# A change to a kernel

A Trainium2 kernel in Tile for eight cores. Each change is traced through the code before it is run; then its result is given, and at the end why.

## The inputs

From the reference program:

~~~python
D_MODEL = 1024
BATCH = 1
SEQ = 1024
DEPTH = 1
CHUNK = 64
MEM_TOKENS = 256
SSM_WIDTH = D_MODEL // 2
SSM_GROUP_CH = 16
SSM_GROUPS = SSM_WIDTH // SSM_GROUP_CH
SSM_STATE = 64
FOX_WIDTH = D_MODEL - SSM_WIDTH
FOX_HEAD_DIM = 64
FOX_HEADS = FOX_WIDTH // FOX_HEAD_DIM
Q_BLOCK = 128
IN_PROJ_COLS = SSM_WIDTH + 3 * FOX_WIDTH + FOX_HEADS
XA_HEADS = 4
XA_HEAD_DIM = D_MODEL // XA_HEADS
FFN_HIDDEN = int(math.ceil(8 * D_MODEL / 3 / 256) * 256)
RMS_EPS = 1e-6
NEG_INF = -1e30
DT_MIN = 1e-3
DT_MAX = 1e-1
kernel_name = "hybrid_s5_fox_memxattn_block"
~~~

The reference program's inputs, by name, type and shape, before any split over the cores:

~~~text
x: bfloat16 [1, 1024, 1024]
mem: bfloat16 [1, 256, 1024]
mix_pre_g: bfloat16 [1024]
w_in: bfloat16 [1024, 2056]
ssm_a_re: bfloat16 [32, 64]
ssm_a_im: bfloat16 [32, 64]
ssm_log_dt: bfloat16 [32]
ssm_b_re: bfloat16 [32, 64, 16]
ssm_b_im: bfloat16 [32, 64, 16]
ssm_c_re: bfloat16 [32, 16, 64]
ssm_c_im: bfloat16 [32, 16, 64]
ssm_d: bfloat16 [512]
ssm_glu_w: bfloat16 [512, 512]
ssm_glu_b: bfloat16 [512]
fox_f_bias: bfloat16 [8]
ssm_out_g: bfloat16 [512]
fox_out_g: bfloat16 [512]
w_out: bfloat16 [1024, 1024]
mix_post_g: bfloat16 [1024]
xa_pre_g: bfloat16 [1024]
mem_g: bfloat16 [1024]
xa_wq: bfloat16 [1024, 1024]
xa_wkv: bfloat16 [1024, 2048]
xa_wo: bfloat16 [1024, 1024]
xa_post_g: bfloat16 [1024]
ffn_pre_g: bfloat16 [1024]
w_gate: bfloat16 [1024, 2816]
w_up: bfloat16 [1024, 2816]
w_down: bfloat16 [2816, 1024]
ffn_post_g: bfloat16 [1024]
~~~

## The kernel

This version passes the check below. Parts that the changes do not touch are left out, as marked.

~~~python
import math
from contextlib import ExitStack
import concourse.bass as bass
import concourse.tile as tile
from concourse import mybir
BF = mybir.dt.bfloat16
FH = mybir.dt.float16
F32 = mybir.dt.float32
ALU = mybir.AluOpType
ACT = mybir.ActivationFunctionType
AX = mybir.AxisListType
P = 128
TWO_PI = 6.2831845
MAGIC = 12582912.0
EPS = 1e-6
NCORES = 8
HID = 2816
def input_shard_spec():
    eight = ("core_a", "core_b", "hbm")
    four = ("core_a", "core_b")
    return {
        "mem": (None, "hbm", None),
# ... lines 23 to 34 left out
def bc(ap, axis, n):
    u = ap.unsqueeze(axis)
    shape = list(u.shape)
    shape[axis] = n
    return u.broadcast_to(shape)
def kernel(tc: tile.TileContext, ins: dict, outs: list) -> None:
    nc = tc.nc
    with nc.allow_non_contiguous_dma(reason="small parameter loads"):
        _body(tc, ins, outs)
def _body(tc, ins, outs):
    nc = tc.nc
    V, S, G, T, Y = nc.vector, nc.scalar, nc.gpsimd, nc.tensor, nc.sync
# ... lines 47 to 49 left out
    with ctx:
        per = ctx.enter_context(tc.sbuf_pool(name="per", bufs=1))
        ps = ctx.enter_context(tc.psum_pool(name="ps", bufs=1))
        def bank(shape, dt=F32, name="bk"):
            return ps.tile(shape, dt, name=name, tag="s", bufs=3)
        def mbank(shape, dt=F32, name="mb"):
            return ps.tile(shape, dt, name=name, tag="m", bufs=1)
        def wide(shape, dt=F32, name="wd"):
            return ps.tile(shape, dt, name=name, tag="w", bufs=2)
        pidS = S.partition_id()
        pidY = Y.partition_id()
        ident = per.tile([P, P], BF, name="ident")
        idh = per.tile([P, P], FH, name="idh")
        wo_all = per.tile([P, 8, 1024], BF, name="wo_all", tag="wout")
        wos = wo_all[:, 0:4]
        wof = wo_all[:, 4:8]
        glw = per.tile([64, 8, 512], BF, name="glw", tag="glw")
        mn_all = per.tile([P, 8, 2048], FH, name="mn_all", tag="mnall")
        gt = per.tile([64, 8, P], FH, name="gt")
        fx = per.tile([P, 8, 64], FH, name="fx")
        xown = per.tile([P, 1024], BF, name="xown")
        g_mpost = per.tile([P, 1024], BF, name="g_mpost")
        g_xpost = per.tile([P, 1024], BF, name="g_xpost")
        g_fpost = per.tile([P, 1024], BF, name="g_fpost")
        gains = per.tile([P, 32], F32, name="gains")
        gmem, gxa, gffn = gains[:, 0:8], gains[:, 8:16], gains[:, 16:24]
        gso, gfo = gains[:, 24:28], gains[:, 28:32]
        glb = per.tile([1, 512], BF, name="glb")
        ones = per.tile([P, P], BF, name="ones")
        mhalf = per.tile([P, 8], F32, name="mhalf")
# ... lines 80 to 83 left out
        wr = ea.tile([P, 8, 4, 64], BF, name="wr", tag="rot")
        wf = ea.tile([P, 8, 1], BF, name="wf")
        gmn = ea.tile([8, P], BF, name="gmn")
        gn = ea.tile([32, P], BF, name="gn")
        par = ea.tile([64, 136], BF, name="par")
        c_b = ea.tile([64, 2, 64], BF, name="c_b")
        row = ea.tile([1, 4], BF, name="row")
        row2 = ea.tile([1, 65], BF, name="row2")
        win = ins["w_in"].rearrange("(k p) c -> p k c", p=P)
        x = ins["x"]
        xq = []
        for i in range(4):
            xq.append(xp.tile([P, 2, 1024], BF, name=f"x{i}", offset=i * 4096))
        def load_x(i):
            Y.dma_start(out=xq[i][:],
                        in_=x[0, i * 256:(i + 1) * 256, :].rearrange("(t p) c -> p t c", p=P))
        def load_w(b):
            S.dma_start(out=wr[:, :, b], in_=win[:, :, bass.ds(pidS * 64 + b * 512, 64)])
        def rstd_of(dst, ssq, n, eps):
            w = ssq.shape[1]
            tmp = per.tile([P, w], F32, name="ms", tag="ms", bufs=4)
            G.tensor_scalar(out=tmp[:], in0=ssq, scalar1=1.0 / n, scalar2=eps,
                            op0=ALU.mult, op1=ALU.add)
            G.tensor_tensor(out=dst, in0=tmp[:], in1=mhalf[:, 0:w], op=ALU.pow)
        def rstd_of2(dst, sa, sb, eps):
            tmp = per.tile([P, 1], F32, name="ms1", tag="ms", bufs=4)
            G.tensor_scalar(out=tmp[:], in0=sa, scalar1=sb, scalar2=eps,
                            op0=ALU.add, op1=ALU.add)
            G.tensor_tensor(out=dst, in0=tmp[:], in1=mhalf[:, 0:1], op=ALU.pow)
        def early(shape, dt, name, **kw):
            return ea.tile(shape, dt, name=name, **kw)
        def t2k(name):
            return ea.tile([P, 512], F32, name=name, tag="t2k", bufs=4)
        def frac_neg(dst, src, tmp):
            V.tensor_scalar(out=tmp, in0=src, scalar1=MAGIC, scalar2=None, op0=ALU.add)
            V.scalar_tensor_tensor(out=dst, in0=tmp, scalar=MAGIC, in1=src,
                                   op0=ALU.subtract, op1=ALU.subtract)
        order = ctx.enter_context(ExitStack())
        order.enter_context(tc.manual_schedule(engines={
            mybir.EngineType.PE, mybir.EngineType.Activation, mybir.EngineType.DVE,
            mybir.EngineType.Pool}))
        load_x(0)
        load_x(1)
        Y.dma_start(out=gmn[:], in_=ins["mix_pre_g"].rearrange("(k p) -> k p", p=P))
        load_w(1)
        load_w(0)
        load_x(2)
        load_w(2)
        load_w(3)
        load_x(3)
        S.dma_start(out=wf[:], in_=win[:, :, bass.ds(pidS + 2048, 1)])
        xt = [xq[i // 2][:, i % 2] for i in range(8)]
        G.memset(ident[:], 0.0)
        G.affine_select(out=ident[:], in_=ident[:], compare_op=ALU.not_equal, fill=1.0,
                        base=0, pattern=[[-1, P]], channel_multiplier=1)
        G.dma_start(out=row[:], in_=ins["ssm_log_dt"][:].unsqueeze(0))
        G.dma_start(out=par[:, 0:4], in_=ins["ssm_a_re"].rearrange("g n -> n g"))
        G.dma_start(out=par[:, 4:8], in_=ins["ssm_a_im"].rearrange("g n -> n g"))
        G.dma_start(out=par[:, 8:72].rearrange("p (g j) -> p g j", g=4),
                    in_=ins["ssm_b_re"].rearrange("g n j -> n g j"))
        G.dma_start(out=par[:, 72:136].rearrange("p (g j) -> p g j", g=4),
                    in_=ins["ssm_b_im"].rearrange("g n j -> n g j"))
        G.dma_start(out=c_b[:, 0], in_=ins["ssm_c_re"].rearrange("g i n -> (g i) n"))
        G.dma_start(out=c_b[:, 1], in_=ins["ssm_c_im"].rearrange("g i n -> (g i) n"))
        G.dma_start(out=row2[:, 0:64], in_=ins["ssm_d"][:].unsqueeze(0))
        G.dma_start(out=row2[:, 64:65], in_=ins["fox_f_bias"][:].unsqueeze(0))
        for o, n, k in ((0, 8, "mem_g"), (8, 8, "xa_pre_g"), (16, 8, "ffn_pre_g"),
                        (24, 4, "ssm_out_g"), (28, 4, "fox_out_g")):
            Y.dma_start(out=gn[o:o + n], in_=ins[k].rearrange("(k p) -> k p", p=P))
        ssx = early([P, 8], F32, "ssx")
        rsx = early([P, 8], F32, "rsx")
        xT = xp.tile([P, 8, 1024], BF, name="xT", offset=16384)
# ... lines 156 to 161 left out
        idf = early([P, P], F32, "idf")
        idd = early([64, 2, 64], BF, "idd")
        sgn = early([P, 1], F32, "sgn")
        dph = early([P, 1], F32, "dph")
# ... lines 166 to 183 left out
        V.tensor_scalar(out=dph2[:], in0=dph[:], scalar1=0.25, scalar2=None, op0=ALU.add)
        V.tensor_scalar(out=scl[:], in0=sgn[:], scalar1=-TWO_PI, scalar2=None, op0=ALU.mult)
        V.tensor_scalar(out=scl2[:], in0=sgn[:], scalar1=TWO_PI, scalar2=None, op0=ALU.mult)
        V.tensor_copy(out=idh[:], in_=ident[:])
        V.tensor_copy(out=idf[:], in_=ident[:])
        V.tensor_copy(out=idd[:], in_=bc(ident[0:64, 0:64], 1, 2))
# ... lines 190 to 192 left out
        ch = early([P, P], F32, "ch")
        gp = early([P, 4, 16, 16], BF, "gp")
        cm2 = early([P, 4, 8, 16], BF, "cm2")
        ex = early([P, 4, 15, 16], BF, "ex")
        adiag = early([P, 8, 16], BF, "adiag")
        pin = early([P, 4, 15, 16], BF, "pin")
        pot = early([P, 8, 7, 16], BF, "pot")
        tri = early([P, P], F32, "tri")
# ... lines 201 to 204 left out
        G.iota(kk[:], pattern=[[1, 9]], base=0, channel_multiplier=0,
               allow_small_or_imprecise_dtypes=True)
        G.iota(ch[:], pattern=[[1, P]], base=0, channel_multiplier=0,
               allow_small_or_imprecise_dtypes=True)
        G.memset(gp[:, :, 0:7], 0.0)
        G.memset(ex[:], 0.0)
        for k in range(8):
            G.tensor_copy(out=adiag[:, 7 - k], in_=ident[:, k * 16:(k + 1) * 16])
        G.memset(pin[:], 0.0)
        for g in range(4):
            G.tensor_copy(out=pin[64:128, g, 7], in_=ident[64:128, 64 + g * 16:80 + g * 16])
        mem = early([P, 1024], BF, "mem")
        wk = early([P, 8, 256], BF, "wk")
        wv = early([P, 8, 256], BF, "wv")
        wq = early([P, 8, 256], BF, "wq")
        wo = early([P, 2, 1024], BF, "wo")
        Y.dma_start(out=mem[:], in_=ins["mem"][0])
        Y.dma_start(out=wq[:], in_=ins["xa_wq"].rearrange("(k p) c -> p k c", p=P))
        wkv = ins["xa_wkv"].rearrange("(k p) c -> p k c", p=P)
        Y.dma_start(out=wk[:], in_=wkv[:, :, bass.ds((pidY // 2) * 256, 256)])
        Y.dma_start(out=wv[:], in_=wkv[:, :, bass.ds((pidY // 2) * 256 + 1024, 256)])
        Y.dma_start(out=wo[:], in_=ins["xa_wo"].rearrange("(k p) c -> p k c", p=P))
        Y.dma_start(out=glb[:], in_=ins["ssm_glu_b"][:].unsqueeze(0))
        Y.dma_start(out=glw[:], in_=ins["ssm_glu_w"].rearrange("(r p) c -> p r c", p=64))
        Y.dma_start(out=wo_all[:], in_=ins["w_out"].rearrange("(k p) c -> p k c", p=P))
        Y.dma_start(out=xown[:], in_=x[0, bass.ds(pidY * 128, 128), :])
        Y.dma_start(out=g_mpost[:], in_=ins["mix_post_g"][:].partition_broadcast(P))
        Y.dma_start(out=g_xpost[:], in_=ins["xa_post_g"][:].partition_broadcast(P))
        Y.dma_start(out=g_fpost[:], in_=ins["ffn_post_g"][:].partition_broadcast(P))
        wgd = ins["w_gate"].rearrange("(k p) c -> p k c", p=P)
        HC = [(i * 512, min(512, HID - i * 512)) for i in range(6)]
        wud = ins["w_up"].rearrange("(k p) c -> p k c", p=P)
        wg0 = per.tile([P, 8, 512], BF, name="wg0")
        wu0 = per.tile([P, 8, 512], BF, name="wu0")
        wgc, wuc = [wg0], [wu0]
        Y.dma_start(out=wg0[:], in_=wgd[:, :, 0:512])
        Y.dma_start(out=wu0[:], in_=wud[:, :, 0:512])
# ... lines 242 to 244 left out
        wAh = early([P, 8, P], FH, "wAh")
        wBh = early([P, 8, 64], FH, "wBh")
        wVh = early([P, 8, 65], FH, "wVh")
        gmix = early([P, 8], F32, "gmix")
        def square_x(tt):
            sq = per.tile([P, 1024], BF, name="sq", tag="sqj", bufs=2)
            S.activation(out=sq[:], in_=xt[tt], func=ACT.Square, accum_out=ssx[:, tt:tt + 1])
        def xpose(tt):
            tp = bank([P, 8, P], BF, "tp")
            for k in range(8):
                T.transpose(out=tp[:, k], in_=xt[tt][:, k * 128:(k + 1) * 128], identity=ident[:])
            return tp
        def xevac(tt, tp):
            V.tensor_copy(out=xT[:, :, tt * 128:(tt + 1) * 128], in_=tp[:])
        pab = [wide([P, 2, 512], F32, "pab") for _ in range(2)]
        def passA(g):
            for k in range(8):
                T.matmul(out=pab[g][:, 0], lhsT=wAh[:, k], rhs=xT[:, k, g * 512:g * 512 + 512],
                         start=k == 0, stop=k == 7)
        def passB(g):
            for k in range(8):
                T.matmul(out=pab[g][0:64, 1], lhsT=wBh[:, k], rhs=xT[:, k, g * 512:g * 512 + 512],
                         start=k == 0, stop=k == 7)
        def passV(g):
            pv = bank([P, 4, 65], F32, "pv")
            for j in range(4):
                tt = 4 * g + j
                for k in range(8):
                    T.matmul(out=pv[:, j], lhsT=xT[:, k, tt * 128:(tt + 1) * 128],
                             rhs=wVh[:, k], start=k == 0, stop=k == 7)
            return pv
        def stats_x(g):
            gs = slice(4 * g, 4 * g + 4)
            rstd_of(rsx[:, gs], ssx[:, gs], 1024, EPS)
        def rows_x(g):
            rbp = bank([P, 512], F32, "rbp")
            for j in range(4):
                T.matmul(out=rbp[:, j * 128:(j + 1) * 128], lhsT=bc(rsx[:, 4 * g + j], 1, P),
                         rhs=idf[:], start=True, stop=True)
            S.copy(out=rB[:, g], in_=rbp[:])
        def evac_u(g):
            V.tensor_tensor(out=uT[64:128, g * 512:g * 512 + 512], in0=pab[g][64:128, 0],
                            in1=rB[64:128, g], op=ALU.mult)
        def evac_q(g):
            V.tensor_tensor(out=qa[0:64, g * 512:g * 512 + 512], in0=pab[g][0:64, 0],
                            in1=rB[0:64, g], op=ALU.mult)
        def evac_k(g):
            V.tensor_tensor(out=ka[0:64, g * 512:g * 512 + 512], in0=pab[g][0:64, 1],
                            in1=rB[0:64, g], op=ALU.mult)
        def evac_f(g, pv):
            gs = slice(4 * g, 4 * g + 4)
            V.tensor_tensor(out=fN[:, gs], in0=pv[:, :, 64], in1=rsx[:, gs], op=ALU.mult)
        def evac_v(g, pv):
            gs = slice(4 * g, 4 * g + 4)
            V.tensor_tensor(out=vN[:, gs, 0:64], in0=pv[:, :, 0:64], in1=bc(rsx[:, gs], 2, 64),
                            op=ALU.mult)
        junk = early([P, 1], F32, "junk")
        def preload(func):
            S.activation(out=junk[:], in_=hpi[:], func=func)
        def warm(n):
            wp = mbank([P, 512], F32, "wp")
            for _ in range(n):
                T.matmul(out=wp[:], lhsT=ones[:], rhs=bc(ones[:], 1, 4), start=True, stop=True)
        def evac_vs(g, pv):
            for j in range(4):
                S.activation(out=vN[:, 4 * g + j, 0:64], in_=pv[:, j, 0:64], func=ACT.Copy,
                             scale=rsx[:, 4 * g + j:4 * g + j + 1])
        warm(6)
        tp0 = xpose(0)
        xevac(0, tp0)
        tp1 = xpose(1)
        xevac(1, tp1)
        for tt in range(4):
            square_x(tt)
        gps = mbank([P, 8], BF, "gps")
        T.transpose(out=gps[:], in_=gmn[:], identity=ident[0:8, 0:8])
        V.tensor_copy(out=gmix[:], in_=gps[:])
        tp2 = xpose(2)
        tp3 = xpose(3)
        warm(3)
        V.scalar_tensor_tensor(out=wAh[:, :, 0:64], in0=wr[:, :, 1], scalar=0.125,
                               in1=bc(gmix[:], 2, 64), op0=ALU.mult, op1=ALU.mult)
        xevac(2, tp2)
        V.tensor_tensor(out=wAh[:, :, 64:128], in0=wr[:, :, 0], in1=bc(gmix[:], 2, 64), op=ALU.mult)
        xevac(3, tp3)
        stats_x(0)
        G.tensor_tensor(out=wBh[:], in0=wr[:, :, 2], in1=bc(gmix[:], 2, 64), op=ALU.mult)
        G.tensor_tensor(out=wVh[:, :, 0:64], in0=wr[:, :, 3], in1=bc(gmix[:], 2, 64), op=ALU.mult)
        G.tensor_tensor(out=wVh[:, :, 64:65], in0=wf[:], in1=bc(gmix[:], 2, 1), op=ALU.mult)
        passA(0)
        pp = mbank([P, 205], F32, "pp")
        T.matmul(out=pp[:, 0:136], lhsT=idd[:].rearrange("p h n -> p (h n)"), rhs=par[:],
                 start=True, stop=True)
        T.matmul(out=pp[:, 136:140], lhsT=ones[0:1], rhs=row[:], start=True, stop=True)
        T.matmul(out=pp[:, 140:205], lhsT=ones[0:1], rhs=row2[:], start=True, stop=True)
        prm = early([P, 205], F32, "prm")
        V.tensor_copy(out=prm[:], in_=pp[:])
        are, aim = prm[:, 0:4], prm[:, 4:8]
        bre = prm[:, 8:72].rearrange("p (g j) -> p g j", g=4)
        bim = prm[:, 72:136].rearrange("p (g j) -> p g j", g=4)
        ldt = prm[:, 136:140]
        d_b, fb = prm[:, 140:204], prm[:, 204:205]
        dtt = early([P, 4], F32, "dtt")
        lam = early([P, 4], F32, "lam")
        th = early([P, 4], F32, "th")
        tmp4 = early([P, 4], F32, "tmp4")
        thn = early([P, 4], F32, "thn")
        ph8 = early([P, 4], F32, "ph8")
        phr = early([P, 4], F32, "phr")
        NA = 4 * 9
        arg = early([P, 2 * NA + 8], F32, "arg")
        argt = early([P, 2 * NA + 8], F32, "argt")
        sc = early([P, 2 * NA + 8], F32, "sc")
        rk = early([P, NA], F32, "rk")
        rk3 = rk[:].rearrange("p (g k) -> p g k", g=4)
        rot = early([P, 2, 512], F32, "rot", tag="rot")
        den = early([P, 4], F32, "den")
        u4 = early([P, 4], F32, "u4")
        w4 = early([P, 4], F32, "w4")
        a0 = arg[:, 0:NA].rearrange("p (g k) -> p g k", g=4)
        a1 = arg[:, NA:2 * NA].rearrange("p (g k) -> p g k", g=4)
        S.activation(out=dtt[:], in_=ldt, func=ACT.Exp)
        rows_x(0)
        G.tensor_tensor(out=den[:], in0=are, in1=are, op=ALU.mult)
        G.tensor_tensor(out=w4[:], in0=aim, in1=aim, op=ALU.mult)
        G.tensor_tensor(out=den[:], in0=den[:], in1=w4[:], op=ALU.add)
        V.tensor_mul(out=lam[:], in0=are, in1=dtt[:])
        V.scalar_tensor_tensor(out=th[:], in0=aim, scalar=1.0 / (2 * math.pi), in1=dtt[:],
                               op0=ALU.mult, op1=ALU.mult)
        V.tensor_tensor(out=rk3, in0=bc(lam[:], 2, 9), in1=bc(kk[:], 1, 4), op=ALU.mult)
        S.activation(out=rk[:], in_=rk[:], func=ACT.Exp)
        tp4 = xpose(4)
        tp5 = xpose(5)
        tp6 = xpose(6)
        square_x(4)
        square_x(5)
        frac_neg(thn[:], th[:], tmp4[:])
        V.tensor_scalar(out=ph8[:], in0=thn[:], scalar1=-8.0, scalar2=None, op0=ALU.mult)
        V.tensor_scalar(out=th[:], in0=thn[:], scalar1=-1.0, scalar2=None, op0=ALU.mult)
        V.tensor_scalar(out=tmp4[:], in0=ph8[:], scalar1=MAGIC, scalar2=None, op0=ALU.add)
        V.tensor_tensor(out=a0, in0=bc(th[:], 2, 9), in1=bc(kk[:], 1, 4), op=ALU.mult)
        V.scalar_tensor_tensor(out=phr[:], in0=tmp4[:], scalar=MAGIC, in1=ph8[:],
                               op0=ALU.subtract, op1=ALU.subtract)
        G.tensor_tensor(out=rot[:, 1].rearrange("p (g c) -> p g c", g=4), in0=bc(phr[:], 2, P),
                        in1=bc(ch[:], 1, 4), op=ALU.mult)
        V.tensor_scalar(out=a1, in0=a0, scalar1=dph[:, 0:1], scalar2=None, op0=ALU.add)
        V.tensor_scalar(out=a0, in0=a0, scalar1=dph2[:, 0:1], scalar2=None, op0=ALU.add)
        V.tensor_scalar(out=arg[:, 2 * NA:2 * NA + 4], in0=th[:], scalar1=0.25, scalar2=None,
                        op0=ALU.add)
        V.tensor_copy(out=arg[:, 2 * NA + 4:2 * NA + 8], in_=th[:])
        frac_neg(sc[:], arg[:], argt[:])
        rtm = t2k("rtm")
        rfr = t2k("rfr")
        rab = t2k("rab")
        G.tensor_scalar(out=rtm[:], in0=rot[:, 1], scalar1=MAGIC, scalar2=None, op0=ALU.add)
        G.tensor_scalar(out=rtm[:], in0=rtm[:], scalar1=MAGIC, scalar2=None, op0=ALU.subtract)
        G.tensor_tensor(out=rfr[:], in0=rtm[:], in1=rot[:, 1], op=ALU.subtract)
        evac_u(0)
        evac_q(0)
        xevac(4, tp4)
        xevac(5, tp5)
        tp7 = xpose(7)
        xevac(6, tp6)
        xevac(7, tp7)
        S.activation(out=sc[:], in_=sc[:], func=ACT.Sin, scale=-TWO_PI)
        square_x(6)
        square_x(7)
        nfb = early([P, 1], F32, "nfb")
        V.tensor_scalar(out=nfb[:], in0=fb, scalar1=-1.0, scalar2=None, op0=ALU.mult)
        G.tensor_copy(out=cdup[:], in_=bc(c_b[:], 2, 2))
        stats_x(1)
        dg = early([P, 4, P], BF, "dg")
        G.tensor_tensor(out=dg[:].rearrange("p g (t i) -> p g t i", t=8), in0=bc(adiag[:], 1, 4),
                        in1=bc(d_b.rearrange("p (g i) -> p g i", g=4), 2, 8), op=ALU.mult)
        us_ps = bank([P, 4, P], F32, "us_ps")
        u8 = uT[64:128].rearrange("p (c s) -> p s c", s=8)
        def us_sel(hf):
            cs = slice(64 * hf, 64 * hf + 64)
            for g in range(4):
                pf = pin[64:128, g].rearrange("p b j -> p (b j)")
                for k in range(8):
                    T.matmul(out=us_ps[:, g, cs], lhsT=pf[:, (7 - k) * 16:(7 - k) * 16 + 128],
                             rhs=u8[:, 7 - k, cs], start=k == 0, stop=k == 7)
        us_sel(0)
        pv0 = passV(0)
        passA(1)
        S.activation(out=rab[:], in_=rfr[:], func=ACT.Abs)
        S.activation(out=rot[:, 1], in_=rfr[:], func=ACT.Sin, scale=scl2[:, 0:1])
        S.activation(out=rot[:, 0], in_=rab[:], func=ACT.Sin, scale=-TWO_PI, bias=hpi[:, 0:1])
        rows_x(1)
        cT = early([P, 2, 64], F32, "cT")
        cps = mbank([P, 160], BF, "cps")
        for ri in range(2):
            T.transpose(out=cps[:, ri * 64:ri * 64 + 64], in_=cdup[:, ri].rearrange("p h n -> p (h n)"),
                        identity=ident[0:64, 0:64])
        T.transpose(out=cps[:, 128:160], in_=gn[:], identity=ident[0:32, 0:32])
        S.copy(out=cT[:].rearrange("p r n -> p (r n)"), in_=cps[:, 0:128])
        S.copy(out=gains[:], in_=cps[:, 128:160])
        evac_vs(0, pv0)
        t1 = early([P, 4, 9], F32, "t1")
        t2 = early([P, 4, 9], F32, "t2")
# ... lines 446 to 449 left out
        v4 = early([P, 4], F32, "v4")
        V.reciprocal(out=den[:], in_=den[:])
        V.tensor_mul(out=abr[:], in0=rk3[:, :, 1], in1=sc[:, 2 * NA:2 * NA + 4])
        V.tensor_mul(out=abi[:], in0=rk3[:, :, 1], in1=sc[:, 2 * NA + 4:2 * NA + 8])
        V.tensor_scalar(out=den[:], in0=den[:], scalar1=sgn[:, 0:1], scalar2=None, op0=ALU.mult)
        V.tensor_scalar(out=abr[:], in0=abr[:], scalar1=-1.0, scalar2=None, op0=ALU.add)
        V.tensor_mul(out=u4[:], in0=abi[:], in1=aim)
        V.tensor_mul(out=fim[:], in0=abi[:], in1=are)
        V.tensor_mul(out=fre[:], in0=abr[:], in1=are)
        V.tensor_mul(out=v4[:], in0=abr[:], in1=aim)
        V.tensor_mul(out=t2[:], in0=rk3, in1=sc[:, NA:2 * NA].rearrange("p (g k) -> p g k", g=4))
        V.tensor_add(out=fre[:], in0=fre[:], in1=u4[:])
        V.tensor_sub(out=fim[:], in0=fim[:], in1=v4[:])
        V.tensor_mul(out=t1[:], in0=rk3, in1=sc[:, 0:NA].rearrange("p (g k) -> p g k", g=4))
        V.tensor_mul(out=fre[:], in0=fre[:], in1=den[:])
        V.tensor_mul(out=fim[:], in0=fim[:], in1=den[:])
        bbr = early([P, 4, 16], F32, "bbr")
        bbi = early([P, 4, 16], F32, "bbi")
        u64 = early([P, 4, 16], F32, "u64")
        w64 = early([P, 4, 16], F32, "w64")
        V.tensor_tensor(out=bbi[:], in0=bc(fre[:], 2, 16), in1=bim, op=ALU.mult)
        V.tensor_tensor(out=w64[:], in0=bc(fim[:], 2, 16), in1=bre, op=ALU.mult)
        V.tensor_tensor(out=bbr[:], in0=bc(fre[:], 2, 16), in1=bre, op=ALU.mult)
        V.tensor_tensor(out=u64[:], in0=bc(fim[:], 2, 16), in1=bim, op=ALU.mult)
        V.tensor_add(out=bbi[:], in0=bbi[:], in1=w64[:])
        V.tensor_sub(out=bbr[:], in0=bbr[:], in1=u64[:])
        hh = t2k("hh")
        hu = t2k("hu")
        hh4 = hh[:].rearrange("p (g k j) -> p g k j", g=4, k=8)
        hu4 = hu[:].rearrange("p (g k j) -> p g k j", g=4, k=8)
        hb = early([P, 4, P], BF, "hb")
        G.tensor_tensor(out=hu4, in0=bc(bbi[:], 2, 8), in1=bc(t2[:, :, 0:8], 3, 16), op=ALU.mult)
        V.tensor_tensor(out=hh4, in0=bc(bbr[:], 2, 8), in1=bc(t1[:, :, 0:8], 3, 16), op=ALU.mult)
        evac_f(0, pv0)
        evac_u(1)
        us_sel(1)
        us = early([P, 4, P], FH, "us")
        S.copy(out=us[:], in_=us_ps[:])
# ... lines 488 to 491 left out
        gc = early([P, 4, 9, 16], F32, "gc")
        gd = early([P, 4, 9, 16], F32, "gd", tag="wAh")
        G.tensor_tensor(out=gb[:], in0=cim, in1=bc(t2[:], 3, 16), op=ALU.mult)
        dec = early([P, 4, P], F32, "dec")
        G.tensor_copy(out=dec[:], in_=bc(rk3[:, :, 8], 2, P))
        G.memset(dec[:, :, 0:1], 0.0)
        V.tensor_sub(out=hb[:].rearrange("p g c -> p (g c)"), in0=hh[:], in1=hu[:])
        hps = mbank([P, 4, P], BF, "hps")
        for g in range(4):
            T.transpose(out=hps[:, g], in_=hb[:, g], identity=ident[:])
        bm = early([P, 4, 192], BF, "bm")
        V.tensor_copy(out=ex[:, :, 7], in_=hb[:, :, 0:16])
        V.tensor_tensor(out=ga[:], in0=cre, in1=bc(t1[:], 3, 16), op=ALU.mult)
        V.tensor_copy(out=bm[:, :, 0:128], in_=hps[:])
        S.copy(out=bm[:, :, 128:192], in_=hps[:, :, 0:64])
        V.tensor_sub(out=gp[:, :, 7:16], in0=ga[:], in1=gb[:])
        G.tensor_tensor(out=gc[:, :, 1:9], in0=cre[:, :, 1:9], in1=bc(t2[:, :, 1:9], 3, 16), op=ALU.mult)
        G.tensor_tensor(out=gd[:, :, 1:9], in0=cim[:, :, 1:9], in1=bc(t1[:, :, 1:9], 3, 16), op=ALU.mult)
        G.tensor_tensor(out=gc[:, :, 1:9], in0=gc[:, :, 1:9], in1=gd[:, :, 1:9], op=ALU.add)
        G.tensor_scalar(out=cm2[:], in0=gc[:, :, 1:9], scalar1=scl[:, 0:1],
                        scalar2=1.0 / TWO_PI, op0=ALU.mult, op1=ALU.mult)
        w0 = bank([P, 512], F32, "w0")
        w1 = bank([P, 512], F32, "w1")
# ... lines 515 to 527 left out
        V.tensor_tensor(out=z0[:], in0=w0[:], in1=rot[:, 0], op=ALU.mult)
        V.tensor_tensor(out=z1[:], in0=w1[:], in1=rot[:, 1], op=ALU.mult)
# ... lines 530 to 532 left out
        S.activation(out=lf[:], in_=fN[:], func=ACT.Softplus, scale=-1.0, bias=nfb[:, 0:1])
        preload(ACT.Gelu_apprx_tanh)
        memT = xp.tile([P, 8, P], FH, name="memT", offset=4096)
# ... lines 536 to 547 left out
        S.copy(out=tzs[:], in_=tz[:])
        V.tensor_add(out=z0[:], in0=z0[:], in1=z1[:])
        V.tensor_tensor_scan(out=li[:], data0=o8[:], data1=lf[:], initial=0.0, op0=ALU.mult,
                             op1=ALU.add)
        V.tensor_sub(out=li[:], in0=li[:], in1=lf[:])
        G.memset(onf[:], 1.0)
        G.memset(tri[:], 1.0)
        G.affine_select(out=tri[:], in_=tri[:], compare_op=ALU.is_ge, fill=0.0, base=0,
                        pattern=[[1, P]], channel_multiplier=-1)
        cps2 = bank([P, 8], F32, "cps2")
        T.matmul(out=cps2[:], lhsT=tri[:], rhs=lf[:], start=True, stop=False)
        T.matmul(out=cps2[:], lhsT=onf[:], rhs=li[:], start=False, stop=True)
        passB(0)
        V.tensor_tensor_scan(out=zz[:], data0=dec[:].rearrange("p g c -> p (g c)"), data1=z0[:],
                             initial=0.0, op0=ALU.mult, op1=ALU.add)
        V.tensor_scalar(out=nc0[:], in0=cps2[:], scalar1=1.0 / 32, scalar2=None, op0=ALU.mult)
        zc = early([P, 4, P], BF, "zc")
        zs = early([P, 4, P], BF, "zs")
        V.tensor_tensor(out=zc[:].rearrange("p g c -> p (g c)"), in0=zz[:], in1=rot[:, 0], op=ALU.mult)
        V.tensor_copy(out=kc[:, :, 2], in_=nc0[:])
        V.tensor_sub(out=nc0[:], in0=nc0[:], in1=kc[:, :, 2])
        V.tensor_tensor(out=zs[:].rearrange("p g c -> p (g c)"), in0=zz[:], in1=rot[:, 1], op=ALU.mult)
        V.tensor_copy(out=kc[:, :, 3], in_=nc0[:])
        V.tensor_sub(out=nc0[:], in0=nc0[:], in1=kc[:, :, 3])
        V.tensor_copy(out=kc[:, :, 4], in_=nc0[:])
# ... lines 573 to 582 left out
        S.copy(out=ka[64:69, 0:512], in_=kp[0][64:69])
        S.copy(out=ka[64:69, 512:1024], in_=kp[1][64:69])
# ... lines 585 to 588 left out
        G.affine_select(out=mq[:], in_=mq[:], compare_op=ALU.is_ge, fill=-1e30, base=0,
                        pattern=[[-1, P]], channel_multiplier=1)
        G.memset(pot[:], 0.0)
        G.tensor_copy(out=pot[:, :, 3], in_=ident[:].rearrange("p (t i) -> p t i", t=8))
        G.memset(mk[:], 0.0)
        G.affine_select(out=mk[:], in_=mk[:], compare_op=ALU.is_ge, fill=-1e30, base=0,
                        pattern=[[1, P]], channel_multiplier=-1)
        mx = early([P, 8], F32, "mx")
        fsend = xp.tile([P, 8, 64], FH, name="fsend", offset=30720)
# ... lines 598 to 618 left out
        def qrows(hf):
            hs = slice(4 * hf, 4 * hf + 4)
            V.tensor_scalar(out=qc[:, hs, 0], in0=mx[:, hs], scalar1=-1.0 / 32, scalar2=None, op0=ALU.mult)
            V.scalar_tensor_tensor(out=qc[:, hs, 1], in0=mx[:, hs], scalar=-1.0 / 32, in1=qc[:, hs, 0],
                                   op0=ALU.mult, op1=ALU.subtract)
            qp = bank([P, 512], F32, "qp")
            for j in range(4):
                T.matmul(out=qp[64:69, j * 128:(j + 1) * 128], lhsT=qc[:, 4 * hf + j],
                         rhs=idh[:], start=True, stop=True)
            S.copy(out=qa[64:69, hf * 512:hf * 512 + 512], in_=qp[64:69])
        def scores(hf, kt):
            q0 = max(kt * 128, hf * 512)
            n = hf * 512 + 512 - q0
            diag = kt * 128 >= hf * 512
            st = bank([P, 512], F32, "st")
            T.matmul(out=st[:, 0:n], lhsT=ka[:, kt * 128:(kt + 1) * 128],
                     rhs=qa[:, q0:q0 + n], start=True, stop=not diag)
            if diag:
                T.matmul(out=st[:, 0:128], lhsT=ident[:], rhs=mk[:], start=False, stop=True)
            pt = xp.tile([P, 512], FH, name=f"pt{hf}_{kt}", offset=16384 + 1024 * (4 * hf + kt))
            S.activation(out=pt[:, 512 - n:512], in_=st[:, 0:n], func=ACT.Exp)
            pts[hf, kt] = pt
        def values(hf):
            hs = slice(4 * hf, 4 * hf + 4)
            ov = bank([P, 4, 65], F32, "ov")
            for j in range(4):
                qt = 4 * hf + j
                for kt in range(qt + 1):
                    T.matmul(out=ov[:, j], lhsT=pts[hf, kt][:, j * 128:(j + 1) * 128],
                             rhs=vN[:, kt], start=kt == 0, stop=kt == qt)
            V.reciprocal(out=rs8[:, hs], in_=ov[:, :, 64])
            V.tensor_tensor(out=fsend[:, hs], in0=ov[:, :, 0:64], in1=bc(rs8[:, hs], 2, 64),
                            op=ALU.mult)
# ... lines 652 to 659 left out
        S.activation(out=ygl[:], in_=yps[:], func=ACT.Gelu_apprx_tanh)
        preload(ACT.Exp)
        wqT = xp.tile([P, 2, 1024], FH, name="wqT", offset=0)
        def wq_t(dt):
            wtp = mbank([P, 8, P], BF, "wtp")
            for k in range(8):
                T.transpose(out=wtp[:, k], in_=wq[:, k, dt * 128:(dt + 1) * 128], identity=ident[:])
            S.copy(out=wqT[:, dt].rearrange("p (k q) -> p k q", k=8), in_=wtp[:])
        ssm_ = early([P, 1], F32, "ssm_")
        rsm = early([P, 1], F32, "rsm")
        sq = per.tile([P, 1024], BF, name="sq", tag="sqj", bufs=2)
        S.activation(out=sq[:], in_=mem[:], func=ACT.Square, accum_out=ssm_[:])
# ... lines 672 to 678 left out
        gT = xp.tile([64, 1024], FH, name="gT", offset=28672)
        g8 = gT[:].rearrange("p (c t) -> p t c", t=8)
        def unselect(hf):
            go = bank([P, 4, P], F32, "go")
            for t in range(4 * hf, 4 * hf + 4):
                pf = pot[:, t].rearrange("p b i -> p (b i)")
                for g in range(4):
                    T.matmul(out=go[0:64, t - 4 * hf], lhsT=pf[:, (3 - g) * 16:(3 - g) * 16 + 64],
                             rhs=ygl[:, g], start=g == 0, stop=g == 3)
            S.copy(out=g8[:, 4 * hf:4 * hf + 4], in_=go[0:64])
# ... lines 689 to 694 left out
        kvT = xp.tile([P, 4, P], FH, name="kvT", offset=6144)
        kvp = mbank([P, 4, P], F32, "kvp")
        def kv_mm(i, w):
            for dt in range(2):
                for k in range(8):
                    T.matmul(out=kvp[:, 2 * i + dt], lhsT=w[:, k, dt * 128:(dt + 1) * 128],
                             rhs=memT[:, k], start=k == 0, stop=k == 7)
# ... lines 702 to 708 left out
        S.copy(out=kvT[:, 0:4], in_=kvp[:])
# ... lines 710 to 712 left out
        mn = xp.tile([P, 2048], FH, name="mn", offset=8192)
        def m_half(hf):
            mp = mbank([P, 4, P], F32, "mp")
            for j in range(4):
                k = 4 * hf + j
                for dt in range(2):
                    T.matmul(out=mp[:, j], lhsT=wqT[:, dt, k * 128:(k + 1) * 128],
                             rhs=kvT[:, dt], start=dt == 0, stop=dt == 1)
            V.tensor_tensor(out=mn[:, hf * 512:hf * 512 + 512].rearrange("p (j m) -> p j m", j=4),
                            in0=mp[:], in1=gB[:, hf], op=ALU.mult)
        def n_half(hf):
            np_ = bank([P, 512], F32, "np_")
            for dt in range(2):
                T.matmul(out=np_[:], lhsT=kvT[:, 2 + dt], rhs=wo[:, dt, hf * 512:hf * 512 + 512],
                         start=dt == 0, stop=dt == 1)
            S.activation(out=mn[:, 1024 + hf * 512:1536 + hf * 512], in_=np_[:], func=ACT.Copy,
                         scale=rsm[:, 0:1])
# ... lines 730 to 734 left out
        T.matmul(out=rbm[:], lhsT=bc(rsm[:, 0], 1, P), rhs=idf[:], start=True, stop=True)
# ... lines 736 to 761 left out
        for i, (c0, cn) in list(enumerate(HC))[1:]:
            for lst, src, nm in ((wgc, wgd, "wg"), (wuc, wud, "wu")):
                t = la.tile([P, 8, cn], BF, name=f"{nm}{i}", offset=off)
# ... lines 765 to 768 left out
        def wd(kt):
            if kt < 8:
                return wd0[:, kt]
            return wd1[:, kt - 8] if kt < 12 else wd2[:, kt - 12]
        two = per.tile([1, P], BF, name="two")
        V.memset(two[:], 1.0)
        st2 = ph.tile([P, 2], F32, name="st2")
        rr2 = ph.tile([P, 2], F32, name="rr2")
        glp = bank([P, 512], F32, "glp")
        T.matmul(out=glp[:], lhsT=two[:], rhs=glb[:], start=True, stop=False)
# ... lines 779 to 784 left out
        sg = ph.tile([P, 512], BF, name="sg")
        S.activation(out=sg[:], in_=glp[:], func=ACT.Tanh, scale=0.5)
        ys = ph.tile([P, 512], FH, name="ys")
        V.scalar_tensor_tensor(out=ys[:], in0=sg[:], scalar=1.0, in1=gnp[:], op0=ALU.add, op1=ALU.mult)
# ... lines 789 to 792 left out
        fT = ph.tile([P, 4, P], FH, name="fT")
        V.tensor_tensor(out=fT[:], in0=ftp[:], in1=bc(gfo, 2, P), op=ALU.mult)
        sq = per.tile([P, 1024], BF, name="sq", tag="sqj", bufs=2)
        S.activation(out=sq[:, 0:512], in_=fxf, func=ACT.Square, accum_out=st2[:, 1:2])
# ... lines 797 to 805 left out
        ysT = ph.tile([P, 4, P], FH, name="ysT")
        V.tensor_tensor(out=ysT[:], in0=ytp[:], in1=bc(gso, 2, P), op=ALU.mult)
        sq = per.tile([P, 1024], BF, name="sq", tag="sqj", bufs=2)
        S.activation(out=sq[:, 0:512], in_=ys[:], func=ACT.Square, accum_out=st2[:, 0:1])
        rstd_of(rr2[:, 0:1], st2[:, 0:1], 512, 4 * EPS)
        zA = ph.tile([P, 1024], F32, name="zA")
# ... lines 812 to 819 left out
        rst = ph.tile([P, 8], F32, name="rst")
        ss = ph.tile([P, 16], F32, name="ss")
        sidx = [0]
        def postnorm(zsrc, res, gpost, name, out_dt=FH):
            i = sidx[0]
            sidx[0] += 1
            zg = ph.tile([P, 1024], F32, name="zg", tag="zg", bufs=1)
            for hf in range(2):
                sl = slice(hf * 512, hf * 512 + 512)
                z = zsrc(hf)
                sq = per.tile([P, 1024], BF, name="sq", tag="sqj", bufs=2)
# ... lines 831 to 834 left out
            xn = ph.tile([P, 1024], out_dt, name=name, tag=name)
# ... lines 836 to 840 left out
        def z1(hf):
            sl = slice(hf * 512, hf * 512 + 512)
            V.scalar_tensor_tensor(out=zA[:, sl], in0=pA[:, sl], scalar=rr2[:, 0:1], in1=zA[:, sl],
                                   op0=ALU.mult, op1=ALU.add)
            return zA[:, sl]
        x1 = postnorm(z1, xown, g_mpost, "x1")
        def pre_transpose(xn, gain, name):
            i = sidx[0]
            sidx[0] += 1
            hT = ph.tile([P, 8, P], FH, name=name, tag="hT", bufs=1)
            for hf in range(2):
# ... lines 852 to 861 left out
                sq = per.tile([P, 1024], BF, name="sq", tag="sqj", bufs=2)
# ... lines 863 to 867 left out
        scp = ph.tile([P, 1], F32, name="scp")
        V.tensor_scalar(out=scp[:], in0=rs_h2, scalar1=1.0 / 16.0, scalar2=None, op0=ALU.mult)
        scn = ph.tile([P, 1], F32, name="scn")
# ... lines 871 to 873 left out
        mxa = ph.tile([P, 4], F32, name="mxa")
        bia = ph.tile([P, 4], F32, name="bia")
        sma = ph.tile([P, 4], F32, name="sma")
        rca = ph.tile([P, 4], F32, name="rca")
        pa_ = ph.tile([P, 1024], FH, name="pa_")
        pxT = ph.tile([P, 8, P], FH, name="pxT")
# ... lines 880 to 908 left out
        def z2(hf):
            return ox[:, hf * 512:hf * 512 + 512]
        x2 = postnorm(z2, x1, g_xpost, "x2")
        wd0 = per.tile([P, 8, 1024], BF, name="wd0", tag="wout")
        Y.dma_start(out=wd0[:], in_=wdd[:, 0:8])
        wd1 = per.tile([P, 4, 1024], BF, name="wd1", tag="glw")
        Y.dma_start(out=wd1[:], in_=wdd[:, 8:12])
        wd2 = per.tile([P, 10, 1024], BF, name="wd2", tag="mnall")
# ... lines 917 to 921 left out
        def down(i, c0, cn, hidT):
            for j in range(cn // 128):
                kt = c0 // 128 + j
                for hf in range(2):
                    T.matmul(out=dn[:, hf * 512:hf * 512 + 512], lhsT=hidT[:, j],
                             rhs=wd(kt)[:, hf * 512:hf * 512 + 512], start=kt == 0, stop=kt == 21)
        for i, (c0, cn) in enumerate(HC):
# ... lines 929 to 936 left out
            sl_ = ph.tile([P, 512], BF, name="sl_", tag="sl_", bufs=2)
            S.activation(out=sl_[:, 0:cn], in_=gp_[:, 0:cn], func=ACT.Silu, scale=rs_h3)
            hid = ph.tile([P, 512], BF, name="hid", tag="hid", bufs=2)
# ... lines 940 to 946 left out
            hidT = ph.tile([P, 4, P], BF, name="hidT", tag="hidT", bufs=2)
# ... lines 948 to 950 left out
        def z3(hf):
            return dn[:, hf * 512:hf * 512 + 512]
        x3 = postnorm(z3, x2, g_fpost, "x3", BF)
        ga = la.tile([P, 8, 1024], BF, name="ga_out", offset=0)
# ... lines 955 to 962 left out
~~~

## The check

Each version is built for the chip and then run in the instruction-level simulator with its race detector on. The run must end, and the outputs must be finite and agree with the reference within bounds. A version can fail by a data race, a semaphore race, a deadlock, NaN or inf, wrong values, a read of memory that it has not written, or a refusal by the build. The simulator fills memory that was never written with NaN and refuses most reads of bytes that still belong to an earlier tile. Tile gives a tile its slot at its first write; tiles of one tag take their slots in the order in which the code first writes them, while other ready work may be reordered; a deadlock over slots is found when the kernel is built.

## Change 1, to the kernel above

~~~diff
--- before.py
+++ after.py
@@ -122,16 +122,18 @@
         order.enter_context(tc.manual_schedule(engines={
             mybir.EngineType.PE, mybir.EngineType.Activation, mybir.EngineType.DVE,
             mybir.EngineType.Pool}))
-        load_x(0)
-        load_x(1)
+        for i in range(4):
+            load_x(i)
         Y.dma_start(out=gmn[:], in_=ins["mix_pre_g"].rearrange("(k p) -> k p", p=P))
-        load_w(1)
-        load_w(0)
-        load_x(2)
-        load_w(2)
-        load_w(3)
-        load_x(3)
-        S.dma_start(out=wf[:], in_=win[:, :, bass.ds(pidS + 2048, 1)])
+        def load_wy(b):
+            Y.dma_start(out=wr[:, :, b], in_=win[:, :, bass.ds(pidY * 64 + b * 512, 64)])
+        load_wy(1)
+        load_wy(0)
+        Y.dma_start(out=row2[:, 0:64], in_=ins["ssm_d"][:].unsqueeze(0))
+        Y.dma_start(out=row2[:, 64:65], in_=ins["fox_f_bias"][:].unsqueeze(0))
+        load_wy(3)
+        Y.dma_start(out=wf[:], in_=win[:, :, bass.ds(pidY + 2048, 1)])
+        load_wy(2)
         xt = [xq[i // 2][:, i % 2] for i in range(8)]
         G.memset(ident[:], 0.0)
         G.affine_select(out=ident[:], in_=ident[:], compare_op=ALU.not_equal, fill=1.0,
@@ -145,8 +147,6 @@
                     in_=ins["ssm_b_im"].rearrange("g n j -> n g j"))
         G.dma_start(out=c_b[:, 0], in_=ins["ssm_c_re"].rearrange("g i n -> (g i) n"))
         G.dma_start(out=c_b[:, 1], in_=ins["ssm_c_im"].rearrange("g i n -> (g i) n"))
-        G.dma_start(out=row2[:, 0:64], in_=ins["ssm_d"][:].unsqueeze(0))
-        G.dma_start(out=row2[:, 64:65], in_=ins["fox_f_bias"][:].unsqueeze(0))
         for o, n, k in ((0, 8, "mem_g"), (8, 8, "xa_pre_g"), (16, 8, "ffn_pre_g"),
                         (24, 4, "ssm_out_g"), (28, 4, "fox_out_g")):
             Y.dma_start(out=gn[o:o + n], in_=ins[k].rearrange("(k p) -> k p", p=P))
@@ -208,11 +208,11 @@
                allow_small_or_imprecise_dtypes=True)
         G.memset(gp[:, :, 0:7], 0.0)
         G.memset(ex[:], 0.0)
+        V.memset(pin[:], 0.0)
         for k in range(8):
-            G.tensor_copy(out=adiag[:, 7 - k], in_=ident[:, k * 16:(k + 1) * 16])
-        G.memset(pin[:], 0.0)
+            V.tensor_copy(out=adiag[:, 7 - k], in_=ident[:, k * 16:(k + 1) * 16])
         for g in range(4):
-            G.tensor_copy(out=pin[64:128, g, 7], in_=ident[64:128, 64 + g * 16:80 + g * 16])
+            V.tensor_copy(out=pin[64:128, g, 7], in_=ident[64:128, 64 + g * 16:80 + g * 16])
         mem = early([P, 1024], BF, "mem")
         wk = early([P, 8, 256], BF, "wk")
         wv = early([P, 8, 256], BF, "wv")
@@ -309,36 +309,7 @@
             for j in range(4):
                 S.activation(out=vN[:, 4 * g + j, 0:64], in_=pv[:, j, 0:64], func=ACT.Copy,
                              scale=rsx[:, 4 * g + j:4 * g + j + 1])
-        warm(6)
-        tp0 = xpose(0)
-        xevac(0, tp0)
-        tp1 = xpose(1)
-        xevac(1, tp1)
-        for tt in range(4):
-            square_x(tt)
-        gps = mbank([P, 8], BF, "gps")
-        T.transpose(out=gps[:], in_=gmn[:], identity=ident[0:8, 0:8])
-        V.tensor_copy(out=gmix[:], in_=gps[:])
-        tp2 = xpose(2)
-        tp3 = xpose(3)
-        warm(3)
-        V.scalar_tensor_tensor(out=wAh[:, :, 0:64], in0=wr[:, :, 1], scalar=0.125,
-                               in1=bc(gmix[:], 2, 64), op0=ALU.mult, op1=ALU.mult)
-        xevac(2, tp2)
-        V.tensor_tensor(out=wAh[:, :, 64:128], in0=wr[:, :, 0], in1=bc(gmix[:], 2, 64), op=ALU.mult)
-        xevac(3, tp3)
-        stats_x(0)
-        G.tensor_tensor(out=wBh[:], in0=wr[:, :, 2], in1=bc(gmix[:], 2, 64), op=ALU.mult)
-        G.tensor_tensor(out=wVh[:, :, 0:64], in0=wr[:, :, 3], in1=bc(gmix[:], 2, 64), op=ALU.mult)
-        G.tensor_tensor(out=wVh[:, :, 64:65], in0=wf[:], in1=bc(gmix[:], 2, 1), op=ALU.mult)
-        passA(0)
-        pp = mbank([P, 205], F32, "pp")
-        T.matmul(out=pp[:, 0:136], lhsT=idd[:].rearrange("p h n -> p (h n)"), rhs=par[:],
-                 start=True, stop=True)
-        T.matmul(out=pp[:, 136:140], lhsT=ones[0:1], rhs=row[:], start=True, stop=True)
-        T.matmul(out=pp[:, 140:205], lhsT=ones[0:1], rhs=row2[:], start=True, stop=True)
         prm = early([P, 205], F32, "prm")
-        V.tensor_copy(out=prm[:], in_=pp[:])
         are, aim = prm[:, 0:4], prm[:, 4:8]
         bre = prm[:, 8:72].rearrange("p (g j) -> p g j", g=4)
         bim = prm[:, 72:136].rearrange("p (g j) -> p g j", g=4)
@@ -357,65 +328,90 @@
         sc = early([P, 2 * NA + 8], F32, "sc")
         rk = early([P, NA], F32, "rk")
         rk3 = rk[:].rearrange("p (g k) -> p g k", g=4)
-        rot = early([P, 2, 512], F32, "rot", tag="rot")
+        rot = early([P, 2, 512], F32, "rott")
         den = early([P, 4], F32, "den")
         u4 = early([P, 4], F32, "u4")
         w4 = early([P, 4], F32, "w4")
         a0 = arg[:, 0:NA].rearrange("p (g k) -> p g k", g=4)
         a1 = arg[:, NA:2 * NA].rearrange("p (g k) -> p g k", g=4)
+        warm(6)
+        pp = mbank([P, 140], F32, "pp")
+        tp0 = xpose(0)
+        xevac(0, tp0)
+        tp1 = xpose(1)
+        xevac(1, tp1)
+        square_x(0)
+        square_x(1)
+        tp2 = xpose(2)
+        xevac(2, tp2)
+        tp3 = xpose(3)
+        xevac(3, tp3)
+        T.matmul(out=pp[:, 0:136], lhsT=idd[:].rearrange("p h n -> p (h n)"), rhs=par[:],
+                 start=True, stop=True)
+        T.matmul(out=pp[:, 136:140], lhsT=ones[0:1], rhs=row[:], start=True, stop=True)
+        V.tensor_copy(out=prm[:, 0:140], in_=pp[:, 0:140])
         S.activation(out=dtt[:], in_=ldt, func=ACT.Exp)
-        rows_x(0)
-        G.tensor_tensor(out=den[:], in0=are, in1=are, op=ALU.mult)
-        G.tensor_tensor(out=w4[:], in0=aim, in1=aim, op=ALU.mult)
-        G.tensor_tensor(out=den[:], in0=den[:], in1=w4[:], op=ALU.add)
+        square_x(2)
+        tp4 = xpose(4)
+        xevac(4, tp4)
         V.tensor_mul(out=lam[:], in0=are, in1=dtt[:])
         V.scalar_tensor_tensor(out=th[:], in0=aim, scalar=1.0 / (2 * math.pi), in1=dtt[:],
                                op0=ALU.mult, op1=ALU.mult)
         V.tensor_tensor(out=rk3, in0=bc(lam[:], 2, 9), in1=bc(kk[:], 1, 4), op=ALU.mult)
+        V.tensor_scalar(out=tmp4[:], in0=th[:], scalar1=MAGIC, scalar2=None, op0=ALU.add)
+        tp5 = xpose(5)
+        xevac(5, tp5)
         S.activation(out=rk[:], in_=rk[:], func=ACT.Exp)
-        tp4 = xpose(4)
-        tp5 = xpose(5)
+        square_x(3)
+        G.tensor_tensor(out=den[:], in0=are, in1=are, op=ALU.mult)
+        G.tensor_tensor(out=w4[:], in0=aim, in1=aim, op=ALU.mult)
+        G.tensor_tensor(out=den[:], in0=den[:], in1=w4[:], op=ALU.add)
+        gps = mbank([P, 8], BF, "gps")
+        T.transpose(out=gps[:], in_=gmn[:], identity=ident[0:8, 0:8])
+        V.tensor_copy(out=gmix[:], in_=gps[:])
+        V.scalar_tensor_tensor(out=thn[:], in0=tmp4[:], scalar=MAGIC, in1=th[:],
+                               op0=ALU.subtract, op1=ALU.subtract)
         tp6 = xpose(6)
-        square_x(4)
-        square_x(5)
-        frac_neg(thn[:], th[:], tmp4[:])
+        xevac(6, tp6)
         V.tensor_scalar(out=ph8[:], in0=thn[:], scalar1=-8.0, scalar2=None, op0=ALU.mult)
         V.tensor_scalar(out=th[:], in0=thn[:], scalar1=-1.0, scalar2=None, op0=ALU.mult)
+        tp7 = xpose(7)
+        V.scalar_tensor_tensor(out=wAh[:, :, 0:64], in0=wr[:, :, 1], scalar=0.125,
+                               in1=bc(gmix[:], 2, 64), op0=ALU.mult, op1=ALU.mult)
+        G.tensor_tensor(out=wAh[:, :, 64:128], in0=wr[:, :, 0], in1=bc(gmix[:], 2, 64), op=ALU.mult)
         V.tensor_scalar(out=tmp4[:], in0=ph8[:], scalar1=MAGIC, scalar2=None, op0=ALU.add)
         V.tensor_tensor(out=a0, in0=bc(th[:], 2, 9), in1=bc(kk[:], 1, 4), op=ALU.mult)
+        xevac(7, tp7)
         V.scalar_tensor_tensor(out=phr[:], in0=tmp4[:], scalar=MAGIC, in1=ph8[:],
                                op0=ALU.subtract, op1=ALU.subtract)
-        G.tensor_tensor(out=rot[:, 1].rearrange("p (g c) -> p g c", g=4), in0=bc(phr[:], 2, P),
-                        in1=bc(ch[:], 1, 4), op=ALU.mult)
         V.tensor_scalar(out=a1, in0=a0, scalar1=dph[:, 0:1], scalar2=None, op0=ALU.add)
         V.tensor_scalar(out=a0, in0=a0, scalar1=dph2[:, 0:1], scalar2=None, op0=ALU.add)
         V.tensor_scalar(out=arg[:, 2 * NA:2 * NA + 4], in0=th[:], scalar1=0.25, scalar2=None,
                         op0=ALU.add)
         V.tensor_copy(out=arg[:, 2 * NA + 4:2 * NA + 8], in_=th[:])
         frac_neg(sc[:], arg[:], argt[:])
-        rtm = t2k("rtm")
-        rfr = t2k("rfr")
-        rab = t2k("rab")
-        G.tensor_scalar(out=rtm[:], in0=rot[:, 1], scalar1=MAGIC, scalar2=None, op0=ALU.add)
-        G.tensor_scalar(out=rtm[:], in0=rtm[:], scalar1=MAGIC, scalar2=None, op0=ALU.subtract)
-        G.tensor_tensor(out=rfr[:], in0=rtm[:], in1=rot[:, 1], op=ALU.subtract)
+        square_x(4)
+        square_x(5)
+        stats_x(0)
+        G.tensor_tensor(out=rot[:, 1].rearrange("p (g c) -> p g c", g=4), in0=bc(phr[:], 2, P),
+                        in1=bc(ch[:], 1, 4), op=ALU.mult)
+        G.tensor_tensor(out=wVh[:, :, 0:64], in0=wr[:, :, 3], in1=bc(gmix[:], 2, 64), op=ALU.mult)
+        G.tensor_tensor(out=wVh[:, :, 64:65], in0=wf[:], in1=bc(gmix[:], 2, 1), op=ALU.mult)
+        passA(0)
+        rows_x(0)
+        S.activation(out=sc[:], in_=sc[:], func=ACT.Sin, scale=-TWO_PI)
+        pd = mbank([P, 65], F32, "pd")
+        T.matmul(out=pd[:], lhsT=ones[0:1], rhs=row2[:], start=True, stop=True)
+        V.tensor_copy(out=prm[:, 140:205], in_=pd[:])
         evac_u(0)
         evac_q(0)
-        xevac(4, tp4)
-        xevac(5, tp5)
-        tp7 = xpose(7)
-        xevac(6, tp6)
-        xevac(7, tp7)
-        S.activation(out=sc[:], in_=sc[:], func=ACT.Sin, scale=-TWO_PI)
+        passA(1)
         square_x(6)
         square_x(7)
         nfb = early([P, 1], F32, "nfb")
         V.tensor_scalar(out=nfb[:], in0=fb, scalar1=-1.0, scalar2=None, op0=ALU.mult)
         G.tensor_copy(out=cdup[:], in_=bc(c_b[:], 2, 2))
         stats_x(1)
-        dg = early([P, 4, P], BF, "dg")
-        G.tensor_tensor(out=dg[:].rearrange("p g (t i) -> p g t i", t=8), in0=bc(adiag[:], 1, 4),
-                        in1=bc(d_b.rearrange("p (g i) -> p g i", g=4), 2, 8), op=ALU.mult)
         us_ps = bank([P, 4, P], F32, "us_ps")
         u8 = uT[64:128].rearrange("p (c s) -> p s c", s=8)
         def us_sel(hf):
@@ -426,12 +422,17 @@
                     T.matmul(out=us_ps[:, g, cs], lhsT=pf[:, (7 - k) * 16:(7 - k) * 16 + 128],
                              rhs=u8[:, 7 - k, cs], start=k == 0, stop=k == 7)
         us_sel(0)
-        pv0 = passV(0)
-        passA(1)
+        rtm = t2k("rtm")
+        rfr = t2k("rfr")
+        rab = t2k("rab")
+        V.tensor_scalar(out=rtm[:], in0=rot[:, 1], scalar1=MAGIC, scalar2=None, op0=ALU.add)
+        V.scalar_tensor_tensor(out=rfr[:], in0=rtm[:], scalar=MAGIC, in1=rot[:, 1],
+                               op0=ALU.subtract, op1=ALU.subtract)
         S.activation(out=rab[:], in_=rfr[:], func=ACT.Abs)
         S.activation(out=rot[:, 1], in_=rfr[:], func=ACT.Sin, scale=scl2[:, 0:1])
         S.activation(out=rot[:, 0], in_=rab[:], func=ACT.Sin, scale=-TWO_PI, bias=hpi[:, 0:1])
         rows_x(1)
+        pv0 = passV(0)
         cT = early([P, 2, 64], F32, "cT")
         cps = mbank([P, 160], BF, "cps")
         for ri in range(2):
@@ -473,6 +474,9 @@
         V.tensor_tensor(out=u64[:], in0=bc(fim[:], 2, 16), in1=bim, op=ALU.mult)
         V.tensor_add(out=bbi[:], in0=bbi[:], in1=w64[:])
         V.tensor_sub(out=bbr[:], in0=bbr[:], in1=u64[:])
+        dg = early([P, 4, P], BF, "dg")
+        G.tensor_tensor(out=dg[:].rearrange("p g (t i) -> p g t i", t=8), in0=bc(adiag[:], 1, 4),
+                        in1=bc(d_b.rearrange("p (g i) -> p g i", g=4), 2, 8), op=ALU.mult)
         hh = t2k("hh")
         hu = t2k("hu")
         hh4 = hh[:].rearrange("p (g k j) -> p g k j", g=4, k=8)
@@ -495,6 +499,7 @@
         dec = early([P, 4, P], F32, "dec")
         G.tensor_copy(out=dec[:], in_=bc(rk3[:, :, 8], 2, P))
         G.memset(dec[:, :, 0:1], 0.0)
+        G.tensor_tensor(out=wBh[:], in0=wr[:, :, 2], in1=bc(gmix[:], 2, 64), op=ALU.mult)
         V.tensor_sub(out=hb[:].rearrange("p g c -> p (g c)"), in0=hh[:], in1=hu[:])
         hps = mbank([P, 4, P], BF, "hps")
         for g in range(4):
~~~

### Trace

1. Hunks in order.
 - Loads: all four `load_x` go first. `wr`, `wf` and `row2` move to `Y`, with `pidY`.
 - `row2` leaves the `G` queue.
 - `pin` and `adiag` are built on `V` instead of `G`.
 - The opening block is rewritten: transposes `tp0`..`tp7` (tag "s", 3 slots), `pp` shrunk to 140 columns, new `pd` (tag "m", 1 slot), `prm` written in two parts, `wAh` upper half on `G`, `passA(1)` earlier.
 - `rot` loses tag "rot" and becomes name "rott".
 - `rtm`/`rfr` move to `V`; `passV(0)` follows `rows_x(1)`.
 - `dg` moves after `bbr`; `wBh` moves after `dec`.

2. Loads. `win[:, :, bass.ds(pidY * 64 + b * 512, 64)]` uses `pidY = Y.partition_id()`, a value of the same engine that issues the DMA. Block b covers columns 512b + 64·pid, the same formula as `load_w`. All of b = 1, 0, 3, 2 are called, so every `wr[:, :, b]` has a writer before its reader in program order. `wf` takes 2048 + pid, as before. `row2[:, 0:64]` and `row2[:, 64:65]` together fill its 65 columns. `load_w` stays defined but uncalled. The Trainium skill's page on DMA says completion on one queue is not FIFO. Each consumer here reads through a tracked tile, so its wait is on the DMA that wrote those bytes rather than on queue order.

3. `pin`, `adiag`. `V.memset(pin[:], 0.0)` precedes the `V` copies into `pin[64:128, g, 7]`. Input and output both start at partition 64. The source `ident` is written by `G.memset` and `G.affine_select` far earlier. `adiag[:, 7 - k]` runs k = 0 → 7, 3 → 4, 7 → 0, all eight filled. Does any earlier `G` work wait on these? The printed `G` readers of `adiag` (`dg`) come later, so no cycle.

4. Tag "m", one slot. First writes in code order: `wp`, `pp`, `gps`, `pd`, `cps`, `hps`. `pp` is named before `tp0`, but it takes the slot only at its first matmul, after `xpose(3)`; `wp` is finished by then. `gps` needs `V.tensor_copy(out=prm[:, 0:140], in_=pp[:, 0:140])`, which stands before it on `V`. `pd` needs `V.tensor_copy(out=gmix[:], in_=gps[:])`, also earlier. `cps` needs the copy of `pd`, earlier too. No later tile is required for releasing an earlier one.

5. Tag "s", three slots. Sequence: tp0..tp7, rbp(0), us_ps, rbp(1), pv0, then the later w0, w1.
 - tp3 needs tp0 gone: `xevac(0, tp0)` stands before it. tp5 needs tp2: `xevac(2)` is earlier. tp7 needs tp4: `xevac(4)` is earlier.
 - rbp(0) needs tp5, us_ps needs tp6, rbp(1) needs tp7: all evacuated before `passA(0)` in the code.
 - pv0 needs rbp(0), released by `S.copy(out=rB[:, 0])` inside `rows_x(0)`.
 - `us_ps` is held until `S.copy(out=us[:], in_=us_ps[:])`. Between it and that copy only rbp(1) and pv0 appear in the printed lines, so three slots suffice.
 - Lines 488 to 491 and 515 to 527 are left out; any bank there follows the copy of `us`.

6. Could the manual order on PE, ACT, DVE and Pool form a cycle? Each cross-engine read in the rewritten block follows its producer in code order. `V` computes `lam` after `S` writes `dtt`, which needs `prm[:, 0:140]`, copied earlier on `V`. `S` does `rk` Exp after `rk3`. `G` writes `wAh[:, :, 64:128]` after `gmix`. `stats_x(0)` comes after `square_x(3)`. PE does `passA(0)` after both halves of `wAh`, and `rows_x(0)` after `rsx`. Every edge points backward in the code, so no deadlock.

7. Values. `tmp4 = th + MAGIC`, then `thn = (tmp4 - MAGIC) - th`, is the body of `frac_neg` unrolled. Is `th` or `tmp4` altered between? Only `xevac(5)`, the `den` work, `gps` and `gmix` lie between on any engine. `th` becomes -thn only afterwards, and `tmp4` is rewritten only after `thn`. The new `rfr = (rtm - MAGIC) - rot[:, 1]` does in one instruction what three did, with `rtm` rounded on its fp32 store, so the integer rounding survives. Its order before `S` overwrites `rot[:, 1]` is a tracked write after read.

8. `prm` split. Columns 0:140 serve `are`, `aim`, `bre`, `bim`, `ldt`; columns 140:205 serve `d_b`, `fb`. `V.tensor_copy(out=prm[:, 140:205], in_=pd[:])` precedes `nfb` on the same engine, and `dg`, now later still. The `pd` matmul reads `row2` [1, 65] with `ones[0:1]`, giving [128, 65]: shapes agree.

9. `wr` against `rot`. Formerly `rot` reused the slot of `wr`. Now `wBh` reads `wr[:, :, 2]` after `dec`, long after `G` first writes `rot`. With the old tag and one slot that would be a wait on a later reader. The line `rot = early([P, 2, 512], F32, "rott")` gives a separate slot, which removes that cycle. `gd` under tag "wAh" waits for `passA(1)`, which is earlier on PE. `passB(0)`, the first printed reader of `wBh`, comes after its write.

10. PSUM sharing. `passA(1)` writes `pab[1]` while `evac_u(0)` reads `pab[0]`, separate tiles. `us_sel(0)` reads columns 8c+s for c < 64, i.e. 0..511 of `uT`, exactly what `evac_u(0)` wrote. `us_sel(1)` starts groups in the same bank after the first half finished: per the Trainium skill's PSUM page, a start clears bits and not data, and the finished halves are no longer accumulated. `pv` and `pp` groups run one after another on PE.

11. New operands. `G` multiplies `wr` and `gmix`, both SBUF, into fp16 `wAh`, the form it already uses for `wBh`; no `G` operand touches PSUM. The `V` versions of `rtm` and `rfr` have both tensors at partition 0, so no differing quadrants.

12. Space. The separate `rot` adds 2·512·4 = 4096 bytes per partition. Printed tiles: `per` about 91.4 KB, `xp` spans 32,768 bytes, printed `ea` tiles about 71 KB with the new slot, roughly 195,000 against about 208 KiB. The left-out `ea` tiles (`rB`, `uT`, `qa`, `ka`, `vN` and others) use a good part of the remaining 18 KB. The total cannot be formed, so a build refusal is not shown but remains the open risk.

13. Weighing. No race, cycle, unwritten read or changed arithmetic emerged. The riskiest new access is the late `G` read of `wr[:, :, 2]` while `rot` is live, closed by the "rott" slot. Space is the only residue. The forecast is a pass.

Verdict before the run: it passes the check (chance of passing: 77 in 100).

### Result

The version passed the check.

## Why change 1 passed

A near version deadlocked:

~~~text
concourse.bass_interp.DeadlockException: Deadlock detected!
Tile rot_279 (needed by I-415, InstTensorTensor from kernel.py::396) is waiting for a slot of tag 'rot' (without tag= or offset=, a tile's tag is its name) of pool 'early' (bufs=1); all of that tag's slots are held by wr_125.
Tile wd0_1361 (needed by I-1362, InstDMACopy from kernel.py::918) is waiting for a slot of tag 'wout' of pool 'per' (bufs=1); all of that tag's slots are held by wo_all_106.
Tile wd1_1363 (needed by I-1364, InstDMACopy from kernel.py::920) is waiting for a slot of tag 'glw' of pool 'per' (bufs=1); all of that tag's slots are held by glw_107.
[cut]
~~~

From that version to this one:

~~~diff
--- before.py
+++ after.py
@@ -329,5 +329,5 @@
         rk = early([P, NA], F32, "rk")
         rk3 = rk[:].rearrange("p (g k) -> p g k", g=4)
-        rot = early([P, 2, 512], F32, "rot", tag="rot")
+        rot = early([P, 2, 512], F32, "rott")
         den = early([P, 4], F32, "den")
         u4 = early([P, 4], F32, "u4")
~~~

The riskiest place was the slot that `rot` used to share with `wr`. `wr = ea.tile([P, 8, 4, 64], BF, name="wr", tag="rot")` takes tag "rot" in a pool with bufs=1. In the new order the first write of `rot` is `G.tensor_tensor(out=rot[:, 1].rearrange(...), ...)`. Two `G` readers of `wr` stand after it: `wVh[:, :, 0:64]` from `wr[:, :, 3]`, and `wBh` from `wr[:, :, 2]`, placed after `dec`.

The line `rot = early([P, 2, 512], F32, "rott")` gives `rot` a tag of its own, so that write waits for no reader of `wr`.

The near version differs only in that line. Its message says that `rot_279`, needed by `I-415`, waits for tag 'rot', "all of that tag's slots are held by wr_125". Under `manual_schedule`, `G` keeps code order, so the write would wait for `wr`'s readers, which stand behind it on the same engine. The waits of `wd0_1361` and `wd1_1363` are likely downstream.

That a tile takes its slot at its first write comes from the check's text, and that it waits while an older tile holds the slot comes from the message; that `wr` holds it until its last reader is done is read from the code, since neither text names the readers. In the kernel before the change the same sharing was safe, since every printed reader of `wr` stood ahead of the `rot` write.

On a chip. No chip run of this version is shown, and a pass in the simulator leaves that open.

The trace in hindsight. The forecast was right. Step 9 decided it, naming the cycle through `wBh`; `wVh` closes the same cycle.

Step 7: "Only `xevac(5)`, the `den` work, `gps` and `gmix` lie between" is false: `xpose(5)`, the `rk` Exp and `square_x(3)` lie there too, and none of them writes `th` or `tmp4`.

Step 7 also says `rfr` "does in one instruction what three did"; it does what two did, and `rtm` with it replaces three.

Step 12: "printed `ea` tiles about 71 KB" recounts to about 66,000 bytes, so the three parts come to about 190,000 rather than 195,000.

The pass settles the open doubt on space, which rested on left-out tiles, and the left-out lines of step 5.

To carry over. When work is reordered around tiles that share a tag with one slot, list every reader of the old tile that now stands behind the new tile's first write on the same in-order engine; a separate tag removes that wait at the price of the extra space.
